# Start-up rework: constant loads moved to the sync queue, and the first weight splits interleaved with the first RMS norm

A Trainium2 kernel in raw Bass, reviewed for correctness before it was run.

## The reference

~~~python
import jax
import jax.numpy as jnp
from jax import lax
import numpy as np
D_MODEL = 2048
BATCH = 1
SEQ = 256
DEPTH = 2
N_HEADS = 32
HEAD_DIM = 64
SWA_KV_HEADS = 4
SWA_WINDOW = 128
Q_BLOCK = 128
NSA_KV_HEADS = 4
CMP_LEN = 32
CMP_STRIDE = 16
CMP_HIDDEN = 512
SEL_LEN = 64
SEL_TOPK = 16
NSA_WINDOW = 512
D_FF = 5632
CONV_WIDTH = 3
RMS_EPS = 1e-6
MASK_VALUE = -1e30
FORCE_VALUE = 1e30
N_MIXERS = 2
N_SWA_LAYERS = (DEPTH + 1) // 2
N_NSA_LAYERS = DEPTH // 2
SWA_IN = N_HEADS * HEAD_DIM + 2 * SWA_KV_HEADS * HEAD_DIM
NSA_IN = N_HEADS * HEAD_DIM + 6 * NSA_KV_HEADS * HEAD_DIM + 3 * N_HEADS
F32 = jnp.float32
kernel_name = 'hybrid_swa_sink_nsa_convffn'
def rmsnorm(x, g):
    xf = x.astype(F32)
    y = xf * lax.rsqrt(jnp.mean(xf * xf, axis=-1, keepdims=True) + RMS_EPS)
    return (y * g.astype(F32)).astype(x.dtype)
def alibi_slopes(n):
    return jnp.exp2(-8.0 * jnp.arange(1, n + 1, dtype=F32) / n)
def masked_softmax(s, valid):
    s = jnp.where(valid, s, MASK_VALUE)
    m = jnp.max(s, axis=-1, keepdims=True)
    e = jnp.where(valid, jnp.exp(s - m), 0.0)
    return e / jnp.maximum(jnp.sum(e, axis=-1, keepdims=True), 1e-30)
def swa_sink_attention(h, w_in, b_in, sinks, w_o, b_o):
    B, S, _ = h.shape
    G = N_HEADS // SWA_KV_HEADS
    nb = S // Q_BLOCK
    proj = h @ w_in + b_in
    q, k, v = jnp.split(proj, [N_HEADS * HEAD_DIM, (N_HEADS + SWA_KV_HEADS) * HEAD_DIM], axis=-1)
    q = q.reshape(B, nb, Q_BLOCK, SWA_KV_HEADS, G, HEAD_DIM).astype(F32) * HEAD_DIM ** -0.5
    k = k.reshape(B, nb, Q_BLOCK, SWA_KV_HEADS, HEAD_DIM).astype(F32)
    v = v.reshape(B, nb, Q_BLOCK, SWA_KV_HEADS, HEAD_DIM).astype(F32)
    def with_prev(t):
        prev = jnp.pad(t[:, :-1], ((0, 0), (1, 0), (0, 0), (0, 0), (0, 0)))
        return jnp.concatenate([prev, t], axis=2)
    kk, vv = with_prev(k), with_prev(v)
    s = jnp.einsum('bnqkgd,bnskd->bnkgqs', q, kk)
    dist = Q_BLOCK + jnp.arange(Q_BLOCK)[:, None] - jnp.arange(2 * Q_BLOCK)[None, :]
    band = (dist >= 0) & (dist < SWA_WINDOW)
    key_pos = jnp.arange(nb)[:, None] * Q_BLOCK - Q_BLOCK + jnp.arange(2 * Q_BLOCK)[None, :]
    valid = band[None] & (key_pos >= 0)[:, None, :]
    slopes = alibi_slopes(N_HEADS).reshape(SWA_KV_HEADS, G)
    s = s - slopes[:, :, None, None] * dist.astype(F32)
    s = jnp.where(valid[:, None, None], s, MASK_VALUE)
    sink = sinks.astype(F32).reshape(SWA_KV_HEADS, G)[:, :, None]
    m = jnp.maximum(jnp.max(s, axis=-1), sink)
    e = jnp.exp(s - m[..., None])
    p = e / (jnp.sum(e, axis=-1, keepdims=True) + jnp.exp(sink - m)[..., None])
    o = jnp.einsum('bnkgqs,bnskd->bnqkgd', p, vv).reshape(B, S, N_HEADS * HEAD_DIM).astype(h.dtype)
    return o @ w_o + b_o
def compress_blocks(kv, pe, w1, b1, w2, b2):
    B, S, G, Dh = kv.shape
    n_cmp = (S - CMP_LEN) // CMP_STRIDE + 1
    idx = jnp.arange(n_cmp)[:, None] * CMP_STRIDE + jnp.arange(CMP_LEN)[None, :]
    blk = kv[:, idx] + pe[None, None, :, None, :]
    blk = blk.transpose(0, 1, 3, 2, 4).reshape(B, n_cmp, G, CMP_LEN * Dh)
    return jax.nn.gelu(blk @ w1 + b1) @ w2 + b2
def cmp_sel_overlap(S):
    n_cmp = (S - CMP_LEN) // CMP_STRIDE + 1
    cs = np.arange(n_cmp) * CMP_STRIDE
    ss = np.arange(S // SEL_LEN) * SEL_LEN
    ov = (cs[:, None] < ss[None, :] + SEL_LEN) & (cs[:, None] + CMP_LEN > ss[None, :])
    return jnp.asarray(ov.astype(np.float32))
def nsa_attention(h, w_in, cmp_pe, cmp_w1, cmp_b1, cmp_w2, cmp_b2, w_o):
    B, S, _ = h.shape
    G = NSA_KV_HEADS
    R = N_HEADS // G
    HD = N_HEADS * HEAD_DIM
    KD = G * HEAD_DIM
    proj = h @ w_in
    splits = [HD + i * KD for i in range(7)]
    q, kc, vc, ks, vs, kw, vw, gate = jnp.split(proj, splits, axis=-1)
    q = q.reshape(B, S, G, R, HEAD_DIM).astype(F32) * HEAD_DIM ** -0.5
    def to_kv(t):
        return t.reshape(B, S, G, HEAD_DIM)
    k_cmp = compress_blocks(to_kv(kc), cmp_pe[0], cmp_w1[0], cmp_b1[0], cmp_w2[0], cmp_b2[0]).astype(F32)
    v_cmp = compress_blocks(to_kv(vc), cmp_pe[1], cmp_w1[1], cmp_b1[1], cmp_w2[1], cmp_b2[1]).astype(F32)
    n_cmp = k_cmp.shape[1]
    cmp_end = jnp.arange(n_cmp) * CMP_STRIDE + CMP_LEN - 1
    overlap = cmp_sel_overlap(S)
    n_sel = S // SEL_LEN
    topk = min(SEL_TOPK, n_sel)
    k_sel = to_kv(ks).astype(F32).reshape(B, n_sel, SEL_LEN, G, HEAD_DIM).transpose(0, 3, 1, 2, 4)
    v_sel = to_kv(vs).astype(F32).reshape(B, n_sel, SEL_LEN, G, HEAD_DIM).transpose(0, 3, 1, 2, 4)
    pad = ((0, 0), (NSA_WINDOW, 0), (0, 0), (0, 0))
    k_win = jnp.pad(to_kv(kw).astype(F32), pad)
    v_win = jnp.pad(to_kv(vw).astype(F32), pad)
    gates = jax.nn.sigmoid(gate.astype(F32)).reshape(B, S, G, R, 3)
    slopes = alibi_slopes(N_HEADS).reshape(G, R)
    bi = jnp.arange(B)[:, None, None, None]
    gi = jnp.arange(G)[None, :, None, None]
    sel_ids = jnp.arange(n_sel)
    sel_off = jnp.arange(SEL_LEN)
    win_off = jnp.arange(Q_BLOCK + NSA_WINDOW)
    q_idx = jnp.arange(Q_BLOCK)
    def query_block(c):
        t0 = c * Q_BLOCK
        t = t0 + q_idx
        qc = lax.dynamic_slice_in_dim(q, t0, Q_BLOCK, axis=1)
        gc = lax.dynamic_slice_in_dim(gates, t0, Q_BLOCK, axis=1)
        d_cmp = t[:, None] - cmp_end[None, :]
        s = jnp.einsum('bqgrd,bngd->bgrqn', qc, k_cmp) - slopes[:, :, None, None] * d_cmp.astype(F32)
        p_cmp = masked_softmax(s, d_cmp >= 0)
        o_cmp = jnp.einsum('bgrqn,bngd->bqgrd', p_cmp, v_cmp)
        imp = jnp.einsum('bgrqn,nj->bgqj', p_cmp, overlap)
        cur = t // SEL_LEN
        causal = sel_ids[None, :] <= cur[:, None]
        forced = (sel_ids[None, :] == 0) | (sel_ids[None, :] == cur[:, None]) | (sel_ids[None, :] == cur[:, None] - 1)
        score = jnp.where(forced, FORCE_VALUE, jnp.where(causal, imp, MASK_VALUE))
        _, top = lax.top_k(score, topk)
        kg = k_sel[bi, gi, top].reshape(B, G, Q_BLOCK, topk * SEL_LEN, HEAD_DIM)
        vg = v_sel[bi, gi, top].reshape(B, G, Q_BLOCK, topk * SEL_LEN, HEAD_DIM)
        pos = (top[..., None] * SEL_LEN + sel_off).reshape(B, G, Q_BLOCK, topk * SEL_LEN)
        blk_ok = jnp.repeat(top <= cur[None, None, :, None], SEL_LEN, axis=-1)
        d_sel = t[None, None, :, None] - pos
        valid_sel = (d_sel >= 0) & blk_ok
        s = jnp.einsum('bqgrd,bgqsd->bgrqs', qc, kg) - slopes[None, :, :, None, None] * d_sel[:, :, None].astype(F32)
        p = masked_softmax(s, valid_sel[:, :, None])
        o_sel = jnp.einsum('bgrqs,bgqsd->bqgrd', p, vg)
        kwc = lax.dynamic_slice_in_dim(k_win, t0, Q_BLOCK + NSA_WINDOW, axis=1)
        vwc = lax.dynamic_slice_in_dim(v_win, t0, Q_BLOCK + NSA_WINDOW, axis=1)
        d_win = q_idx[:, None] + NSA_WINDOW - win_off[None, :]
        key_pos = t0 - NSA_WINDOW + win_off
        valid_win = (d_win >= 0) & (d_win < NSA_WINDOW) & (key_pos >= 0)[None, :]
        s = jnp.einsum('bqgrd,bsgd->bgrqs', qc, kwc) - slopes[:, :, None, None] * d_win.astype(F32)
        p = masked_softmax(s, valid_win)
        o_win = jnp.einsum('bgrqs,bsgd->bqgrd', p, vwc)
        o = gc[..., 0:1] * o_cmp + gc[..., 1:2] * o_sel + gc[..., 2:3] * o_win
        return o.reshape(B, Q_BLOCK, HD)
    out = lax.map(query_block, jnp.arange(S // Q_BLOCK))
    out = out.transpose(1, 0, 2, 3).reshape(B, S, HD).astype(h.dtype)
    return out @ w_o
def causal_dwconv(a, w, b):
    S = a.shape[1]
    ap = jnp.pad(a, ((0, 0), (CONV_WIDTH - 1, 0), (0, 0)))
    y = b + ap[:, 0:S] * w[0]
    for kk in range(1, CONV_WIDTH):
        y = y + ap[:, kk:kk + S] * w[kk]
    return y
def conv_ffn(h, w_gate, w_up, conv_w, conv_b, w_down):
    a = causal_dwconv(h @ w_gate, conv_w, conv_b)
    return (jax.nn.silu(a) * (h @ w_up)) @ w_down
def setup_inputs(seed: int = 0) -> dict:
    key = jax.random.key(seed)
    ks = iter(jax.random.split(key, 32))
    def rnd(shape, scale):
        return jax.random.normal(next(ks), shape, jnp.float32) * scale
    HD = N_HEADS * HEAD_DIM
    return {
        'x': rnd((BATCH, SEQ, D_MODEL), 1.0),
        'norm_g': 1.0 + rnd((DEPTH, 4, D_MODEL), 0.02),
        'swa_w_in': rnd((N_SWA_LAYERS, D_MODEL, SWA_IN), D_MODEL ** -0.5),
        'swa_b_in': rnd((N_SWA_LAYERS, SWA_IN), 0.02),
        'swa_sinks': rnd((N_SWA_LAYERS, N_HEADS), 0.5),
        'swa_w_o': rnd((N_SWA_LAYERS, HD, D_MODEL), HD ** -0.5),
        'swa_b_o': rnd((N_SWA_LAYERS, D_MODEL), 0.02),
        'nsa_w_in': rnd((N_NSA_LAYERS, D_MODEL, NSA_IN), D_MODEL ** -0.5),
        'nsa_cmp_pe': rnd((N_NSA_LAYERS, 2, CMP_LEN, HEAD_DIM), 0.1),
        'nsa_cmp_w1': rnd((N_NSA_LAYERS, 2, CMP_LEN * HEAD_DIM, CMP_HIDDEN), (CMP_LEN * HEAD_DIM) ** -0.5),
        'nsa_cmp_b1': rnd((N_NSA_LAYERS, 2, CMP_HIDDEN), 0.02),
        'nsa_cmp_w2': rnd((N_NSA_LAYERS, 2, CMP_HIDDEN, HEAD_DIM), CMP_HIDDEN ** -0.5),
        'nsa_cmp_b2': rnd((N_NSA_LAYERS, 2, HEAD_DIM), 0.02),
        'nsa_w_o': rnd((N_NSA_LAYERS, HD, D_MODEL), HD ** -0.5),
        'ffn_w_gate': rnd((DEPTH, D_MODEL, D_FF), D_MODEL ** -0.5),
        'ffn_w_up': rnd((DEPTH, D_MODEL, D_FF), D_MODEL ** -0.5),
        'ffn_conv_w': rnd((DEPTH, CONV_WIDTH, D_FF), CONV_WIDTH ** -0.5),
        'ffn_conv_b': rnd((DEPTH, D_FF), 0.02),
        'ffn_w_down': rnd((DEPTH, D_FF, D_MODEL), D_FF ** -0.5),
    }
def reference(x, norm_g, swa_w_in, swa_b_in, swa_sinks, swa_w_o, swa_b_o,
              nsa_w_in, nsa_cmp_pe, nsa_cmp_w1, nsa_cmp_b1, nsa_cmp_w2, nsa_cmp_b2, nsa_w_o,
              ffn_w_gate, ffn_w_up, ffn_conv_w, ffn_conv_b, ffn_w_down):
    for i in range(DEPTH):
        g = norm_g[i]
        h = rmsnorm(x, g[0])
        j = i // N_MIXERS
        if i % N_MIXERS == 0:
            mix = swa_sink_attention(h, swa_w_in[j], swa_b_in[j], swa_sinks[j], swa_w_o[j], swa_b_o[j])
        else:
            mix = nsa_attention(h, nsa_w_in[j], nsa_cmp_pe[j], nsa_cmp_w1[j], nsa_cmp_b1[j],
                                nsa_cmp_w2[j], nsa_cmp_b2[j], nsa_w_o[j])
        x = x + rmsnorm(mix, g[1])
        h = rmsnorm(x, g[2])
        x = x + rmsnorm(conv_ffn(h, ffn_w_gate[i], ffn_w_up[i], ffn_conv_w[i], ffn_conv_b[i], ffn_w_down[i]), g[3])
    return x
_drawn_inputs = setup_inputs
def setup_inputs(seed=0):
    import zlib
    import numpy as np
    out = dict(_drawn_inputs(seed))
    spreads = {}
    factors = {'nsa_cmp_b1': 6.862, 'nsa_cmp_b2': 4.131, 'ffn_conv_b': 3.557}
    for name, (base, spread) in spreads.items():
        noise = np.random.default_rng([zlib.crc32(name.encode()), seed]).standard_normal(out[name].shape)
        drawn = base * np.exp(spread * noise) if base else spread * noise
        out[name] = jnp.asarray(drawn.astype(out[name].dtype))
    for name, factor in factors.items():
        out[name] = (out[name] * factor).astype(out[name].dtype)
    return out
~~~

## The kernel before

This version passed the check below.

Parts that the change does not touch are left out, as marked.

~~~python
from contextlib import ExitStack
import numpy as np
import concourse.bass as bass
from concourse import mybir
F32 = mybir.dt.float32
F32R = mybir.dt.float32r
ALU = mybir.AluOpType
ACT = mybir.ActivationFunctionType
P = 128
S = 256
D = 2048
F = 5632
HD = 64
NH = 32
GROUPS = 4
HPG = NH // GROUPS
KT = D // P
FT = F // P
UNIT = 512
UT = UNIT // P
NF = F // UNIT
CK = 2
CW = CK * UNIT
RING = 4
CH = KT // CK
CHF = FT // CK
WINDOW = 128
CMP_LEN, CMP_STRIDE = 32, 16
NC = (S - CMP_LEN) // CMP_STRIDE + 1
EPS = 1e-6
FAR = 1e30
NO_KEY = 1e20
CAUSAL = S // 2 * 3
TT = S // P
NP = 16
KV0, Q0, O0, FF0, DN0 = 0, 1, 5, 9, 31
KC1, KS1, KW1, WK1, WV1, Q1, O1, FF1, DN1 = 35, 36, 37, 38, 39, 40, 44, 48, 70
UNITS = 74
LAG = 3
# ... lines 40 to 42 left out
CHUNKS = first_chunk(UNITS)
# ... lines 44 to 54 left out
def build_program(nc, x, gains, stream, b_in, b_o, sinks, conv, pe, b1, w2, b2k, b2v, w_gates, out):
    with ExitStack() as ctx:
        def sb(name, shape, dt=F32, c=ctx):
            return c.enter_context(nc.sbuf_tensor(name, [P] + shape if isinstance(shape, list) else shape, dt))
        def sem(name):
            return ctx.enter_context(nc.semaphore(name))
        sets = [ctx.enter_context(nc.psum_tensor(f"set{i}", [P, UT, 512], F32)) for i in range(2)]
# ... lines 62 to 93 left out
        hold = ctx.enter_context(nc.sbuf_tensor("hold_h", [P, KT * 2 * S], F32R))
# ... lines 95 to 162 left out
        half_ready, evacuated = sem("half_ready"), sem("evacuated")
        const_in, late_in, filled = sem("const_in"), sem("late_in"), sem("filled")
        x_in = [sem(f"x_in{q}") for q in range(4)]
        prepared = sem("prepared")
        x_ready, sq_ready, sq_used, mean_ready = sem("x_ready"), sem("sq_ready"), sem("sq_used"), sem("mean_ready")
        root_ready, rnorm_ready = sem("root_ready"), sem("rnorm_ready")
# ... lines 169 to 174 left out
        probs_turned, turned_copied = sem("probs_turned"), sem("turned_copied")
        o_ready, o_hi_ready, o_read = sem("o_ready"), sem("o_hi_ready"), sem("o_read")
        cw_ready, conv_step, gate_ready = sem("cw_ready"), sem("conv_step"), sem("gate_ready")
        hid_f, hid_hi, hid_ready = sem("hid_f"), sem("hid_hi"), sem("hid_ready")
# ... lines 179 to 188 left out
        N_CONST = 11
        def items_before(layer, g=0):
            return (0 if layer == 0 else GROUPS * HPG) + g * len(attention_items(layer))
        def bias_before(layer):
            return 0 if layer == 0 else HPG + 3 * HPG
# ... lines 194 to 196 left out
            return (0 if layer == 0 else GROUPS * n_staged[0]) + n_staged[layer] * (g + 1)
        def set_of(u):
            if u in (KV0, KC1, KW1, WV1):
                return 1
            if Q0 <= u <= O0 or Q1 <= u <= O1 or u in (KS1, WK1):
                return 0
            base = next(b for b in (DN1, FF1, O1, DN0, FF0, O0) if u >= b)
            return (u - base) % 2
        def before_in_set(u):
            for v in range(u - 1, -1, -1):
                if set_of(v) == set_of(u):
                    return v
            return None
        block = ctx.enter_context(nc.Block())
        @block.sync
        def _(sp):
            for q in range(4):
                sp.dma_start(xT[:, q * 4:(q + 1) * 4, :], x[:, q * 4:(q + 1) * 4, :]).then_inc(x_in[q], 16)
            for s in range(RING):
                sp.dma_start(raw[:, s, :], stream[s]).then_inc(raw_in[s], 16)
            turns = stream.rearrange("(n s) p c -> n s p c", s=RING)
            with sp.Fori(0, CHUNKS // RING - 1) as n:
                for s in range(RING):
                    sp.wait_ge(lo_ready, n * RING + (s + 1))
                    sp.dma_start(raw[:, s, :], turns[n + 1, s]).then_inc(raw_in[s], 16)
            for c in range(CH):
                sp.wait_ge(out_ready, c + 1)
                sp.dma_start(out[:, c * CK:(c + 1) * CK, :], xT[:, c * CK:(c + 1) * CK, :]).then_inc(out_done, 16)
            sp.wait_ge(out_done, 16 * CH)
        @block.gpsimd
        def _(pool):
            nc.gpsimd.memset(ones[:], 1.0).then_inc(filled, 1)
            nc.gpsimd.memset(eps[:], EPS).then_inc(filled, 1)
            nc.gpsimd.memset(ident[:], 0.0).then_inc(filled, 1)
            pool.wait_ge(filled, 3)
            nc.gpsimd.affine_select(out=ident[:], in_=ident[:], compare_op=ALU.not_equal, fill=1.0, base=0,
                                    pattern=[[-1, P]], channel_multiplier=1).then_inc(filled, 1)
            pool_sem = [0]
            made = sem("made")
# ... lines 236 to 249 left out
            def bias_tables(layer):
# ... lines 251 to 254 left out
                for i in range(HPG):
                    slope = float(np.exp2(np.float32(-8.0 * (i + 1) / NH)))
                    step(nc.gpsimd.tensor_scalar(bias[:, i, :], dist[:], slope, 1.0, ALU.mult, ALU.mult))
                    causal(bias[:, i, :], layer == 0).then_inc(bias_ready, 1)
                if layer == 1:
# ... lines 260 to 262 left out
                    for i in range(HPG):
                        slope = float(np.exp2(np.float32(-8.0 * (i + 1) / NH)))
                        step(nc.gpsimd.tensor_scalar(bias_c[:, :, i, :], dist[:, 0:2 * NP].rearrange("p (t n) -> p t n", t=TT),
                                                     slope, 1.0, ALU.mult, ALU.mult))
                    nc.gpsimd.affine_select(out=bias_c[:], in_=bias_c[:], compare_op=ALU.is_ge, fill=FAR, base=1 - CMP_LEN,
                                            pattern=[[P, TT], [0, HPG], [-CMP_STRIDE, NP]],
# ... lines 269 to 278 left out
            def stage(layer, g):
# ... lines 280 to 288 left out
                else:
                    pool.wait_ge(exp_ready, before)
                    cp(sinks_g[:], sinks_sb[:, bass.ds(g * HPG, HPG)]).then_inc(staged, 1)
                    cp(neg_sinks_g[:], neg_sinks[:, bass.ds(g * HPG, HPG)]).then_inc(staged, 1)
                pool.wait_ge(o_ready, before)
                cp(v_g[:, 0, :, :], v_nat[:, 0, :, bass.ds(g * HD, HD)]).then_inc(v_staged, 1)
                if layer == 1:
                    nc.gpsimd.tensor_tensor(vc_g[:].rearrange("p a b d -> p (a b) d"),
                                            vc_rep[:, bass.ds(g * HD, HD)].unsqueeze(1).to_broadcast([P, HPG, HD]),
                                            own_head[:].unsqueeze(2).to_broadcast([P, HPG, HD]),
                                            ALU.mult).then_inc(v_staged, 1)
                    cp(v_g[:, 1, :, :], v_nat[:, 1, :, bass.ds(g * HD, HD)]).then_inc(v_staged, 1)
            for layer in range(2):
# ... lines 302 to 306 left out
                if layer == 0:
                    pool.wait_ge(prepared, 1)
                else:
                    pool.wait_ge(kc_ready, 1)
# ... lines 311 to 314 left out
                with pool.Fori(0, GROUPS - 1) as g:
                    for n, (i, kind) in enumerate(items):
                        if kind == "sel":
                            continue
                        pool.wait_ge(scores_read, g * len(items) + (items_before(layer) + n + 1))
                        pool.sem_inc(passed_pool, 1)
                        t = bias_c[:].rearrange("p a b n -> p (a b n)") if kind == "cmp" else bias[:, i, :]
                        nc.gpsimd.tensor_scalar(t, t, 0.25, 1.0, ALU.mult, ALU.mult).then_inc(bias_ready, 1)
                    stage(layer, g + 1)
                ff = FF0 if layer == 0 else FF1
                pool.wait_ge(chunk_used, first_chunk(ff))
                nc.gpsimd.tensor_copy(cw[:].rearrange("p a b -> p (a b)"), conv_sb[:, layer, 0, :]).then_inc(cw_ready, 1)
                with pool.Fori(1, NF) as f:
                    pool.wait_ge(conv_step, f * 3 + layer * 3 * NF)
                    nc.gpsimd.tensor_copy(cw[:].rearrange("p a b -> p (a b)"),
                                          conv_sb[:, layer, f, :]).then_inc(cw_ready, 1)
        @block.tensor
        def _(pe):
# ... lines 333 to 390 left out
            def attention(layer, u_q, g, last):
# ... lines 392 to 429 left out
                def outputs(s):
# ... lines 431 to 436 left out
                    if starts or kind == "swa" and i % 2 == 0:
                        pe.wait_ge(o_read, 1 + pairs + i // 2)
                    if starts:
                        rows = slice(i // 2 * 2 * NP, (i // 2 + 1) * 2 * NP)
# ... lines 441 to 463 left out
            def after_q0(layer):
                def after(c):
# ... lines 466 to 486 left out
                    for g in range(GROUPS):
                        o = ps_o[0:NC, g * HD:(g + 1) * HD]
                        for t in range(UT):
                            mm(o, cmp_h[:, 1, t, g * NC:(g + 1) * NC], w2v_sb[:, t, :], start=t == 0, stop=False)
                        ins = mm(o, ones[0:1, 0:NC], b2v_sb[0:1, :], start=False, stop=True)
                    pe.wait_ge(wg_ready, 1)
                    for tt in range(TT):
# ... lines 494 to 506 left out
            for layer in range(2):
# ... lines 508 to 530 left out
                def o_waits(c):
                    if c >= 6:
                        pe.wait_ge(o_read, 1 + 16 * layer + CK * c + 2)
                    elif c == 0:
                        pe.wait_ge(o_read, 1 + 16 * layer + 12)
                g = GROUPS - 1
                unit(o0, os_, waits=o_waits, tile_before=attention(layer, UT * (q0 + g + 1), g, True))
                for u in range(o0 + 1, o0 + 4):
                    unit(u, os_)
                postnorm(2 * layer)
                unit(ff, hs, waits=h_waits(2 * layer + 1), after_chunk=x_squares_after(2 * layer + 1))
                pe.wait_ge(root_ready, 4 * layer + 3)
                unit(ff + 1, hs)
                with pe.Fori(0, NF - 1) as f:
                    for u in (ff + 2, ff + 3):
                        unit(u, hs, lp=(f, 2 * CH, 2 * UT))
                def hid_waits(c):
                    if c % 2 == 0 and c // 2 >= NF - 2:
                        pe.wait_ge(hid_ready, NF * layer + c // 2 + 1)
                    elif c == 0:
                        pe.wait_ge(hid_ready, NF * layer + NF - 2)
                for u in range(dn, dn + 4):
                    unit(u, hid, waits=hid_waits if u == dn else None)
                postnorm(2 * layer + 1)
        @block.scalar
        def _(act):
            A = nc.scalar.activation
            consts = ((g_sb, gains), (conv_sb, conv), (b_in_sb, b_in), (b_o_sb, b_o),
                      (sinks_sb, sinks.partition_broadcast(P)), (b1_sb, b1))
            for dst, src in consts:
                act.dma_start(dst[:], src).then_inc(const_in, 16)
            for h in range(2):
                half_p = slice(h * HD, (h + 1) * HD)
                act.dma_start(pe_sb[half_p], pe).then_inc(const_in, 16)
                act.dma_start(b2k_sb[half_p, :], b2k).then_inc(const_in, 16)
            act.dma_start(b2v_sb[0:1, :], b2v).then_inc(const_in, 16)
            def split(g0, more=0, turn=0):
                slot = g0 % RING
                act.wait_ge(raw_in[slot], turn + 16 * (g0 // RING + 1))
                if g0 >= RING:
                    act.wait_ge(chunk_used, more + (g0 - RING + 1))
                A(whi[:, slot, :], raw[:, slot, :], ACT.Copy).then_inc(hi_ready, 1)
            def loop_terms(lp):
                return (lp[0] * lp[1], lp[0] * (lp[1] // RING * 16), lp[0] * lp[2]) if lp else (0, 0, 0)
            def unit_first_half(u, lp=None, bias_of=None, scale=1.0, width=S):
                more, _, more_e = loop_terms(lp)
                n = CHF if (DN0 <= u < DN0 + 4 or u >= DN1) else CH
                act.wait_ge(chunk_used, more + (first_chunk(u) + n))
                st = set_of(u)
                if bias_of is None:
                    if scale == 1.0:
                        A(half[:, st, :, 0:width], sets[st][:, :, 0:width], ACT.Copy).then_inc(half_ready, UT)
                    else:
                        for t in range(UT):
# ... lines 585 to 589 left out
            def unit(u, evac, lp=None, done=RING):
# ... lines 591 to 593 left out
                last = u == UNITS - 1
                for c in range(done, n + (0 if last else RING - 1)):
                    split(g0 + c, more, turn)
                evac()
                if not last:
                    split(g0 + n + RING - 1, more, turn)
            def finish_norm(mean, k):
                A(spare[:], eps[:], ACT.Sqrt)
                act.wait_ge(mean_ready, k + 1)
                A(root[:], mean, ACT.Sqrt, bias=eps[:], scale=1.0 / D).then_inc(root_ready, 1)
            def x_squares(n, q):
                if q >= 2:
                    act.wait_ge(sq_used, 3 * n + q - 1)
                A(sq_sum[:] if q % 2 else squares[:], xT[:, q * 4:(q + 1) * 4, :], ACT.Square).then_inc(sq_ready, 1)
            def first_norm():
                for q in range(4):
                    act.wait_ge(x_in[q], 16)
                    x_squares(0, q)
                act.wait_ge(filled, 4)
                finish_norm(ps_mean_x[0], 0)
                for q in range(4):
                    act.wait_ge(hf_ready, q + 1)
                    A(hs[:, q * 4:(q + 1) * 4, 0:S], half[:, q % 2], ACT.Copy).then_inc(h_hi_ready, 1)
            def prenorm(n, gain, u):
                g0 = first_chunk(u)
                for c in range(CH):
                    act.wait_ge(x_ready, CH * (n - 1) + c + 1)
                    for kt in range(c * CK, (c + 1) * CK):
                        ins = A(hs[:, kt, 0:S], xT[:, kt, :], ACT.Copy, scale=g_sb[:, gain, kt:kt + 1])
                    ins.then_inc(h_hi_ready, 1)
                    if c % 2:
                        x_squares(n, c // 2)
                        for ahead in ((), (4,), (5,), (6, 7))[c // 2]:
                            split(g0 + ahead)
            def y_evac(u, n, k, bias_of=None):
                def evac():
                    st = set_of(u)
                    if k < 3 or bias_of is not None:
                        unit_first_half(u, None, bias_of)
# ... lines 633 to 646 left out
            def attention(layer, g, last):
                items = attention_items(layer)
                ib = items_before(layer) + g * len(items)
                pairs = 16 * layer + 4 * g
                at = attention_slots(layer, last)
# ... lines 652 to 660 left out
                def exponents(s):
# ... lines 662 to 669 left out
                    for t in range(TT):
                        cols = slice(ends[t], ends[t + 1])
                        ins = A(probs[:, s % LAG, cols], scored[:, b, cols], ACT.Exp, bias=neg_max[:, b, t:t + 1],
                                scale=-1.0, accum_out=sums[:, b, t:t + 1])
# ... lines 674 to 681 left out
                def step(tile):
                    for s in at[tile]:
                        if s == 0:
                            act.wait_ge(staged, staged_after(layer, g))
                        o = s - LAG - 2
                        if o >= 0 and items[o][0] % 2 == 1 and items[o][1] in ("swa", "win"):
                            pair_high(o)
                        if LAG <= s < len(items) + LAG:
                            copy_turned(s - LAG)
                        if s < len(items):
                            exponents(s)
                return step
            def attention_unit(u, evac, step, lp=None):
                more, turn, _ = loop_terms(lp)
                g0 = first_chunk(u)
                for tile in range(CH * UT):
                    step(tile)
                    if tile >= UT and tile % UT == 0:
                        split(g0 + RING + tile // UT - 1, more, turn)
                evac()
                split(g0 + CH + RING - 1, more, turn)
            for g in range(RING):
                split(g)
            act.wait_ge(const_in, 16 * N_CONST)
            for layer in range(2):
                q0, o0, ff, dn = ((Q0, O0, FF0, DN0), (Q1, O1, FF1, DN1))[layer]
                if layer == 0:
                    first_norm()
                    unit(KV0, lambda: unit_first_half(KV0, bias_of=lambda t: b_in_sb[:, 16 + t:17 + t]))
                else:
                    prenorm(2, 4, KC1)
                    def kc_evac():
                        finish_norm(ps_mean_x[2], 4)
                        act.dma_start(wg_raw[:], w_gates).then_inc(late_in, 16)
                        act.dma_start(w2k_sb[:, :, 0:HD], w2[:, 0]).then_inc(late_in, 16)
                        act.dma_start(w2k_sb[:, :, HD:P], w2[:, 0]).then_inc(late_in, 16)
                        act.dma_start(w2v_sb[:], w2[:, 1]).then_inc(late_in, 16)
                        unit_first_half(KC1)
                    unit(KC1, kc_evac, done=CH)
                    for n, u in enumerate((KS1, KW1)):
                        unit(u, lambda u=u: unit_first_half(u))
                        act.wait_ge(block_built, n + 1)
                        A(blocks[n][:, :, 0, :], block_f[:], ACT.Copy).then_inc(block_hi, 1)
                        if n == 0:
                            act.wait_ge(late_in, 64)
                            A(wg_split[:, :, 0, :], wg_raw[:], ACT.Copy).then_inc(wg_hi, 1)
                    for n, u in enumerate((WK1, WV1)):
# ... lines 729 to 733 left out
                def after_values():
# ... lines 735 to 743 left out
                    for par in range(2):
                        hp = slice(par * HD, (par + 1) * HD)
                        ins = A(kc_all[hp].rearrange("p (g a n) -> p g a n", g=GROUPS, a=2)[:, :, par, 0:NC],
                                ps_turned[hp, 0:GROUPS * NC].rearrange("p (g n) -> p g n", g=GROUPS),
                                ACT.Identity, bias=b2k_sb[hp])
                    ins.then_inc(kc_ready, 1)
                    act.wait_ge(gate_dot, 1)
# ... lines 751 to 756 left out
                def q_evac(u, lp=None):
                    if layer == 1:
                        return lambda: unit_first_half(u, lp)
                    if lp is None:
                        return lambda: unit_first_half(u, lp, scale=-HD ** -0.5, bias_of=lambda t: b_q[:, t:t + 1])
                    return lambda: unit_first_half(
                        u, lp, scale=-HD ** -0.5, bias_of=lambda t: b_q[:, bass.ds(lp[0] * UT + (UT + t), 1)])
                if layer == 0:
                    act.wait_ge(prepared, 1)
                def q0_evac():
                    after_values()
# ... lines 768 to 772 left out
                with act.Fori(0, GROUPS - 1) as g:
                    lp = (g, CH, UT)
                    attention_unit(q0 + 1, q_evac(q0 + 1, lp), attention(layer, g, False), lp)
                bias_of = (lambda k: lambda t: b_o_sb[:, k * UT + t:k * UT + t + 1]) if layer == 0 else lambda k: None
                n = 2 * layer
                attention_unit(o0, y_evac(o0, n, 0, bias_of(0)), attention(layer, GROUPS - 1, True))
# ... lines 779 to 782 left out
                def ffn_pair(ff, lp, f, first=False):
# ... lines 784 to 790 left out
                    for c in range(RING, CH):
                        split(g0 + c, more, turn)
                    act.wait_ge(conv_step, f * 3 + (3 * NF * layer + 3))
                    A(gate[:], gate[:], ACT.Silu).then_inc(gate_ready, 1)
                    for c in range(CH, CH + RING - 1):
                        split(g0 + c, more, turn)
                    unit_first_half(ff + 1, lp)
                    split(g0 + CH + RING - 1, more, turn)
                    act.wait_ge(hid_f, f + (NF * layer + 1))
                    A(hid[:, bass.ds(f * UT, UT), 0:S], gate[:], ACT.Copy).then_inc(hid_hi, 1)
                ffn_pair(ff, None, 0, True)
                with act.Fori(0, NF - 1) as f:
                    ffn_pair(ff + 2, (f, 2 * CH, 2 * UT), f + 1)
                for k in range(4):
                    unit(dn + k, y_evac(dn + k, n + 1, k))
                finish_norm(ps_mean, 4 * layer + 3)
        @block.vector
        def _(dve):
            V = nc.vector
            dve.wait_ge(const_in, 16 * N_CONST)
            V.tensor_scalar(b_q[:], b_in_sb[:, 0:16], -HD ** -0.5, None, ALU.mult).then_inc(o_read, 1)
            V.tensor_scalar(neg_sinks[:], sinks_sb[:], -1.0, None, ALU.mult).then_inc(prepared, 1)
            def split(g0, more=0):
                slot = g0 % RING
                dve.wait_ge(hi_ready, more + (g0 + 1))
                V.tensor_tensor(wlo[:, slot, :], raw[:, slot, :], whi[:, slot, :].bitcast(F32),
                                ALU.subtract).then_inc(lo_ready, 1)
            def loop_terms(lp):
                return (lp[0] * lp[1], lp[0] * lp[2]) if lp else (0, 0)
            def unit(u, evac, lp=None, done=RING):
                more, _ = loop_terms(lp)
                n = CHF if (DN0 <= u < DN0 + 4 or u >= DN1) else CH
                g0 = first_chunk(u)
                last = u == UNITS - 1
                for c in range(done, n + (0 if last else RING - 1)):
                    split(g0 + c, more)
                evac()
                if not last:
                    split(g0 + n + RING - 1, more)
            def add_halves(u, dst, lp=None, scale=None, width=S):
                _, more_e = loop_terms(lp)
                st = set_of(u)
                for t in range(UT):
                    dve.wait_ge(half_ready, more_e + (UT * u + t + 1))
                    b, h = sets[st][:, t, width:2 * width], half[:, st, t, 0:width]
                    if scale is None:
                        ins = V.tensor_tensor(dst(t), h, b, ALU.add)
                    else:
                        ins = V.scalar_tensor_tensor(dst(t), b, scale, h, ALU.mult, ALU.add)
                    ins.then_inc(evacuated, 1)
            def finish_norm(k):
                dve.wait_ge(root_ready, k + 1)
                V.reciprocal(rnorm[:], root[:]).then_inc(rnorm_ready, 1)
                dve.wait_ge(rnorm_ready, k + 1)
            def first_norm():
                n, gain = 0, 0
                finish_norm(0)
                def scaled(q):
                    for t in range(UT):
                        ins = V.scalar_tensor_tensor(half[:, q % 2, t, :], xT[:, q * 4 + t, :],
                                                     g_sb[:, gain, q * 4 + t:q * 4 + t + 1], rnorm[:], ALU.mult, ALU.mult)
                    ins.then_inc(hf_ready, 1)
                def low(q):
                    dve.wait_ge(h_hi_ready, 4 * n + q + 1)
                    V.tensor_tensor(hs[:, q * 4:(q + 1) * 4, S:2 * S], half[:, q % 2],
                                    hs[:, q * 4:(q + 1) * 4, 0:S].bitcast(F32), ALU.subtract).then_inc(h_ready, 1)
                scaled(0)
                scaled(1)
                for q in range(4):
                    low(q)
                    if q + 2 < 4:
                        dve.wait_ge(h_ready, 4 * n + q + 1)
                        scaled(q + 2)
            def row_of_r(tiles):
                return rnorm[:].unsqueeze(1).to_broadcast([P, tiles, S])
            def low_of_h(n, gain, c):
                dve.wait_ge(h_hi_ready, 4 + CH * (n - 1) + (c + 1))
                for kt in range(c * CK, (c + 1) * CK):
                    ins = V.scalar_tensor_tensor(hs[:, kt, S:2 * S], xT[:, kt, :], g_sb[:, gain, kt:kt + 1],
                                                 hs[:, kt, 0:S].bitcast(F32), ALU.mult, ALU.subtract)
                ins.then_inc(h_ready, 1)
            def norms(n, gain, u=None):
                dve.wait_ge(y_scaled, 12 * n + 4)
                finish_norm(2 * n + 1)
                for c in range(CH):
                    part = slice(c * CK, (c + 1) * CK)
                    V.tensor_tensor(y[:, part, :], y[:, part, :], row_of_r(CK), ALU.mult).then_inc(y_scaled, 1)
                    if u is not None and c >= 1:
                        low_of_h(n + 1, gain + 1, c - 1)
# ... lines 880 to 882 left out
                    if u is not None:
                        for ahead in {5: (4,), 7: (5,)}.get(c, ()):
                            split(first_chunk(u) + ahead)
                if u is not None:
                    low_of_h(n + 1, gain + 1, CH - 1)
                    split(first_chunk(u) + 6)
                    split(first_chunk(u) + 7)
            def times_r(u, t, k):
                dve.wait_ge(evacuated, UT * (u + 1))
                V.tensor_tensor(t, t, row_of_r(t.shape[1]), ALU.mult).then_inc(summed, 1)
                dve.wait_ge(summed, k)
            def y_evac(u, n, k):
                def evac():
# ... lines 896 to 903 left out
                    for t in range(UT):
                        if k == 3:
                            dve.wait_ge(y_sq_ready, 7 * n + 3 + (t + 1))
                        kt = k * UT + t
                        ins = V.tensor_scalar(y[:, kt, :], y[:, kt, :], g_sb[:, 2 * n + 1, kt:kt + 1], None, ALU.mult)
                    ins.then_inc(y_scaled, 1)
                return evac
            def attention(layer, g, last):
                items = attention_items(layer)
                ib = items_before(layer) + g * len(items)
                at = attention_slots(layer, last)
                tb = 8 * GROUPS * layer + g * HPG
# ... lines 916 to 945 left out
                def normalize(s):
# ... lines 947 to 949 left out
                    if kind == "cmp":
# ... lines 951 to 956 left out
                        gates_c = gates_g[:].rearrange("p t (h k) -> p t h k", k=3)[:, :, :, 0]
                        V.tensor_tensor(sum_c[:], sum_c[:], gates_c, ALU.mult).then_inc(cmp_step, 1)
                        dve.wait_ge(cmp_step, g * 6 + 6)
                        V.tensor_tensor(probs_c[:], probs_c[:], sum_c[:].unsqueeze(3).to_broadcast([P, TT, HPG, NP]),
                                        ALU.mult).then_inc(probs_ready, 1)
                        return
                    tot = sums
# ... lines 964 to 971 left out
                    for t in range(TT):
                        e = probs[:, s % LAG, ends[t]:ends[t + 1]]
                        r = recip[:, b, t:t + 1]
                        if kind == "swa":
                            ins = V.tensor_scalar(e, e, r, None, ALU.mult)
                        else:
                            c = 3 * i + which[kind]
                            ins = V.tensor_scalar(e, e, r, gates_g[:, t, c:c + 1], ALU.mult, ALU.mult)
                    ins.then_inc(probs_ready, 1)
                def pair_low(s):
# ... lines 982 to 984 left out
                    V.tensor_tensor(at_pair[:, S:2 * S], ps_o[:, 0:S], at_pair[:, 0:S].bitcast(F32),
                                    ALU.subtract).then_inc(o_read, 1)
                def step(tile):
                    for s in at[tile]:
                        o = s - LAG - 2
                        if o >= 0 and items[o][0] % 2 == 1 and items[o][1] in ("swa", "win"):
                            pair_low(o)
                        if s < len(items):
                            add_bias(s)
                        if 1 <= s < len(items) + 1:
                            normalize(s - 1)
                return step
            def attention_unit(u, evac, step, lp=None):
                more, _ = loop_terms(lp)
                g0 = first_chunk(u)
                for tile in range(CH * UT):
                    step(tile)
                    if tile >= UT and tile % UT == 1:
                        split(g0 + RING + tile // UT - 1, more)
                evac()
                split(g0 + CH + RING - 1, more)
            def duplicate(which):
                for j in range(GROUPS):
                    src = k_raw[(j % 2) * HD:(j % 2) * HD + HD, which, j // 2, :]
                    for h in range(2):
                        ins = V.tensor_copy(k_dup[h * HD:(h + 1) * HD, which, j, :], src)
                ins.then_inc(k_dup_ready, 1)
            def build_blocks(n):
                for j in range(GROUPS):
                    hp = (j % 2) * HD
                    for par in range(2):
                        a = kc_raw[hp:hp + HD, n, j // 2, par:par + 1]
                        kv = bass.AP(tensor=a.tensor, offset=a.offset, ap=[a.ap[0], [2, KT], [CMP_STRIDE, NC]])
                        emb = pe_sb[hp:hp + HD, n, par:CMP_LEN:2].unsqueeze(2).to_broadcast([HD, KT, NC])
                        ins = V.tensor_tensor(block_f[par * HD:(par + 1) * HD, :, j * NC:(j + 1) * NC], kv, emb, ALU.add)
                ins.then_inc(block_built, 1)
            for g in range(RING):
                split(g)
            for layer in range(2):
                q0, o0, ff, dn = ((Q0, O0, FF0, DN0), (Q1, O1, FF1, DN1))[layer]
                if layer == 0:
                    for q in range(4):
                        dve.wait_ge(x_in[q], 16)
                    first_norm()
                    unit(KV0, lambda: add_halves(KV0, lambda t: (k_raw if t < 2 else v_raw)[:, 0, t % 2, :]))
                    dve.wait_ge(evacuated, UT * (KV0 + 1))
                    duplicate(0)
                else:
                    def kc_evac():
                        finish_norm(4)
                        add_halves(KC1, lambda t: kc_raw[:, t // 2, t % 2, :])
                    unit(KC1, kc_evac, done=CH)
                    times_r(KC1, kc_raw[:].rearrange("p a b s -> p (a b) s"), 1)
                    build_blocks(0)
                    for n, u in enumerate((KS1, KW1)):
                        unit(u, lambda: add_halves(u, lambda t: (k_raw if t < 2 else v_raw)[:, n, t % 2, :]))
# ... lines 1041 to 1052 left out
                    for n, u in enumerate((WK1, WV1)):
                        w = GROUPS * NC
                        def evac():
                            for t in range(UT):
# ... lines 1057 to 1059 left out
                                st = set_of(u)
                                V.scalar_tensor_tensor(cmp_z[:, t, :], sets[st][:, t, w:2 * w], b1_sb[:, n, t:t + 1],
                                                       half[:, st, t, 0:w], ALU.add, ALU.add).then_inc(evacuated, 1)
                        unit(u, evac)
                def q_dst(t):
                    return qg[:, t, :]
                def q_evac(u, lp):
# ... lines 1067 to 1075 left out
                    for t in range(UT):
                        dve.wait_ge(q_summed, more_e + (UT * (u - q0) + t + 1))
                        V.scalar_tensor_tensor(qg[:, t, :], half[:, st, t, :], -HD ** -0.5, rnorm[:],
                                               ALU.mult, ALU.mult).then_inc(evacuated, 1)
                def q0_evac():
                    if layer == 1:
                        dve.wait_ge(rnorm_turned, 1)
                        dve.wait_ge(kc_ready, 1)
                        V.tensor_scalar(neg_r[:], ps_turned[:, S:2 * S].rearrange("p (t c) -> p t c", t=TT)[:, :, 0],
                                        -1.0, None, ALU.mult).then_inc(neg_r_ready, 1)
                        dve.wait_ge(gate_exp, 1)
                        V.tensor_scalar(gates[:], gates[:], 1.0, None, ALU.add).then_inc(gate_plus, 1)
# ... lines 1088 to 1100 left out
                def ffn_pair(ff, lp, f, first=False):
# ... lines 1102 to 1111 left out
                    dve.wait_ge(evacuated, more_e + UT * (ff + 1))
                    V.tensor_tensor(gate_in[:, :, 2:], gate_in[:, :, 2:], row_of_r(UT), ALU.mult).then_inc(ffn_scaled, 1)
                    dve.wait_ge(ffn_scaled, scaled + 1)
                    dve.wait_ge(cw_ready, f + (NF * layer + 1))
# ... lines 1116 to 1133 left out
                    dve.wait_ge(evacuated, more_e + UT * (ff + 2))
                    V.tensor_tensor(up[:, :, 2:], up[:, :, 2:], row_of_r(UT), ALU.mult).then_inc(ffn_scaled, 1)
                    dve.wait_ge(ffn_scaled, scaled + 2)
                    dve.wait_ge(gate_ready, f + (NF * layer + 1))
                    V.tensor_tensor(gate[:], gate[:], up[:, :, 2:], ALU.mult).then_inc(hid_f, 1)
                    dve.wait_ge(hid_hi, f + (NF * layer + 1))
                    V.tensor_tensor(hid[:, bass.ds(f * UT, UT), S:2 * S], gate[:],
# ... lines 1141 to 1148 left out
def kernel(**a):
# ... lines 1150 to 1188 left out
    for name, v in arrays.items():
        arrays[name] = v = np.ascontiguousarray(v)
        args[name] = nc.dram_tensor(f"in_{name}", v.shape, mybir.dt.from_np(v.dtype), kind="ExternalInput").ap()
    out = nc.dram_tensor("out_y", [P, KT, S], F32, kind="ExternalOutput").ap()
# ... lines 1193 to 1197 left out
~~~

## The change

The start of the kernel is reordered so that ACT's squares and root of the first RMS norm no longer sit behind the constant loads and all of the first four weight splits. The eleven constant loads leave the ACT queue and are issued by SP between the ring loads: the norm gains after the first weight chunk, the rest after the fourth. ACT squares `x` as soon as it lands and performs its four high-part splits around the square root. DVE spreads its four low-part splits through `first_norm` and waits for the constants only when it first needs them.

~~~diff
--- before.py
+++ after.py
@@ -211,10 +211,18 @@
         @block.sync
         def _(sp):
             for q in range(4):
                 sp.dma_start(xT[:, q * 4:(q + 1) * 4, :], x[:, q * 4:(q + 1) * 4, :]).then_inc(x_in[q], 16)
+            consts = [(g_sb[:], gains), (conv_sb[:], conv), (b_in_sb[:], b_in), (b_o_sb[:], b_o),
+                      (sinks_sb[:], sinks.partition_broadcast(P)), (b1_sb[:], b1), (b2v_sb[0:1, :], b2v)]
+            for h in range(2):
+                half_p = slice(h * HD, (h + 1) * HD)
+                consts += [(pe_sb[half_p], pe), (b2k_sb[half_p, :], b2k)]
+            assert len(consts) == N_CONST
             for s in range(RING):
                 sp.dma_start(raw[:, s, :], stream[s]).then_inc(raw_in[s], 16)
+                for dst, src in (consts[0:1], [], [], consts[1:])[s]:
+                    sp.dma_start(dst, src).then_inc(const_in, 16)
             turns = stream.rearrange("(n s) p c -> n s p c", s=RING)
             with sp.Fori(0, CHUNKS // RING - 1) as n:
                 for s in range(RING):
                     sp.wait_ge(lo_ready, n * RING + (s + 1))
@@ -554,17 +562,8 @@
                 postnorm(2 * layer + 1)
         @block.scalar
         def _(act):
             A = nc.scalar.activation
-            consts = ((g_sb, gains), (conv_sb, conv), (b_in_sb, b_in), (b_o_sb, b_o),
-                      (sinks_sb, sinks.partition_broadcast(P)), (b1_sb, b1))
-            for dst, src in consts:
-                act.dma_start(dst[:], src).then_inc(const_in, 16)
-            for h in range(2):
-                half_p = slice(h * HD, (h + 1) * HD)
-                act.dma_start(pe_sb[half_p], pe).then_inc(const_in, 16)
-                act.dma_start(b2k_sb[half_p, :], b2k).then_inc(const_in, 16)
-            act.dma_start(b2v_sb[0:1, :], b2v).then_inc(const_in, 16)
             def split(g0, more=0, turn=0):
                 slot = g0 % RING
                 act.wait_ge(raw_in[slot], turn + 16 * (g0 // RING + 1))
                 if g0 >= RING:
@@ -608,10 +607,13 @@
             def first_norm():
                 for q in range(4):
                     act.wait_ge(x_in[q], 16)
                     x_squares(0, q)
+                split(0)
                 act.wait_ge(filled, 4)
                 finish_norm(ps_mean_x[0], 0)
+                for g in range(1, RING):
+                    split(g)
                 for q in range(4):
                     act.wait_ge(hf_ready, q + 1)
                     A(hs[:, q * 4:(q + 1) * 4, 0:S], half[:, q % 2], ACT.Copy).then_inc(h_hi_ready, 1)
             def prenorm(n, gain, u):
@@ -699,15 +701,13 @@
                     if tile >= UT and tile % UT == 0:
                         split(g0 + RING + tile // UT - 1, more, turn)
                 evac()
                 split(g0 + CH + RING - 1, more, turn)
-            for g in range(RING):
-                split(g)
-            act.wait_ge(const_in, 16 * N_CONST)
             for layer in range(2):
                 q0, o0, ff, dn = ((Q0, O0, FF0, DN0), (Q1, O1, FF1, DN1))[layer]
                 if layer == 0:
                     first_norm()
+                    act.wait_ge(const_in, 16 * N_CONST)
                     unit(KV0, lambda: unit_first_half(KV0, bias_of=lambda t: b_in_sb[:, 16 + t:17 + t]))
                 else:
                     prenorm(2, 4, KC1)
                     def kc_evac():
@@ -806,11 +806,8 @@
                 finish_norm(ps_mean, 4 * layer + 3)
         @block.vector
         def _(dve):
             V = nc.vector
-            dve.wait_ge(const_in, 16 * N_CONST)
-            V.tensor_scalar(b_q[:], b_in_sb[:, 0:16], -HD ** -0.5, None, ALU.mult).then_inc(o_read, 1)
-            V.tensor_scalar(neg_sinks[:], sinks_sb[:], -1.0, None, ALU.mult).then_inc(prepared, 1)
             def split(g0, more=0):
                 slot = g0 % RING
                 dve.wait_ge(hi_ready, more + (g0 + 1))
                 V.tensor_tensor(wlo[:, slot, :], raw[:, slot, :], whi[:, slot, :].bitcast(F32),
@@ -843,8 +840,12 @@
                 V.reciprocal(rnorm[:], root[:]).then_inc(rnorm_ready, 1)
                 dve.wait_ge(rnorm_ready, k + 1)
             def first_norm():
                 n, gain = 0, 0
+                split(0)
+                dve.wait_ge(const_in, 16 * N_CONST)
+                V.tensor_scalar(b_q[:], b_in_sb[:, 0:16], -HD ** -0.5, None, ALU.mult).then_inc(o_read, 1)
+                V.tensor_scalar(neg_sinks[:], sinks_sb[:], -1.0, None, ALU.mult).then_inc(prepared, 1)
                 finish_norm(0)
                 def scaled(q):
                     for t in range(UT):
                         ins = V.scalar_tensor_tensor(half[:, q % 2, t, :], xT[:, q * 4 + t, :],
@@ -854,11 +855,14 @@
                     dve.wait_ge(h_hi_ready, 4 * n + q + 1)
                     V.tensor_tensor(hs[:, q * 4:(q + 1) * 4, S:2 * S], half[:, q % 2],
                                     hs[:, q * 4:(q + 1) * 4, 0:S].bitcast(F32), ALU.subtract).then_inc(h_ready, 1)
                 scaled(0)
+                split(1)
                 scaled(1)
                 for q in range(4):
                     low(q)
+                    if q < 2:
+                        split(q + 2)
                     if q + 2 < 4:
                         dve.wait_ge(h_ready, 4 * n + q + 1)
                         scaled(q + 2)
             def row_of_r(tiles):
@@ -1017,10 +1021,8 @@
                         kv = bass.AP(tensor=a.tensor, offset=a.offset, ap=[a.ap[0], [2, KT], [CMP_STRIDE, NC]])
                         emb = pe_sb[hp:hp + HD, n, par:CMP_LEN:2].unsqueeze(2).to_broadcast([HD, KT, NC])
                         ins = V.tensor_tensor(block_f[par * HD:(par + 1) * HD, :, j * NC:(j + 1) * NC], kv, emb, ALU.add)
                 ins.then_inc(block_built, 1)
-            for g in range(RING):
-                split(g)
             for layer in range(2):
                 q0, o0, ff, dn = ((Q0, O0, FF0, DN0), (Q1, O1, FF1, DN1))[layer]
                 if layer == 0:
                     for q in range(4):
~~~

## The check

The check is the build for the chip, then a run in the instruction-level simulator with its race detector on. The run must end, and the outputs must be finite and agree with the reference within bounds. The ways it can end:

A. it passes
B. a data race: two accesses to the same memory (SBUF, PSUM or DRAM) that nothing orders, a PSUM bank conflict among them
C. a semaphore race: a wait that different increments can meet, or an increment or clear that is not ordered with a wait and can change what the wait sees
D. deadlock or hang: instructions wait on each other for ever, whether the build finds the cycle, the simulator stops, or the run times out
E. NaN or inf turns up in an output or on the way
F. wrong values: finite, but they differ from the reference by more than the check allows
G. a read of memory that was never written or still holds another tile's data, or an access out of bounds
H. the build refuses the kernel: no space, an operand or instruction that the hardware rules do not allow, or a check of the builder such as low-precision accumulation
I. the chip stops the program with an error

## The review, before the run

**Constant loads, `const_in`.** The new list holds 7 entries plus 2 × 2 from the `h` loop, which is 11. This matches `N_CONST = 11` and is asserted. `(consts[0:1], [], [], consts[1:])[s]` issues 1 + 0 + 0 + 10 = 11, each once. Both visible waits ask for the full 176, so arrival order does not matter although all the loads share one semaphore. Inside `block.sync` the name `pe` is still the DRAM argument, because only `block.tensor` shadows it. Destinations and sources are unchanged, and SP and ACT are both HWDGE issuers.

**Readers of the constants.**
- DVE waits for 176 before `b_q`, `neg_sinks` and the first `g_sb` read in `scaled(0)`. The earlier `split(0)` touches only `raw`, `whi` and `wlo`.
- ACT now waits after `first_norm()`. Before that it reads `xT`, `raw`, `eps`, the mean and `half`, none of which is a constant load. `b_in_sb` is first read in the KV0 evacuation, after the wait.
- Pool reads `sinks_sb` and `neg_sinks` behind `pool.wait_ge(prepared, 1)`, and DVE raises `prepared` after its own wait. Pool reads `conv_sb` only after `chunk_used` reaches the FFN.
- PE reads `b2v_sb` in layer 1, long after those chains.

**Deadlock at start-up: the place deserving the least trust.** ACT runs squares 0 to 3, `split(0)`, root, splits 1 to 3, then the four `hs` copies. DVE runs `split(0)`, constants, reciprocal, `scaled(0)`, `split(1)`, `scaled(1)`, `low(0)`, `split(2)`, `scaled(2)`, `low(1)`, `split(3)` and the rest.
- ACT squares 2 and 3 wait for `sq_used` 1 and 2. PE raises these from `sq_ready` and the `ones` tile, with no need of DVE.
- DVE `split(0)` waits for `hi_ready` ≥ 1, which needs only squares, `raw_in[0]` and ACT.
- ACT's root waits for `mean_ready`, from PE. DVE's `finish_norm(0)` then gets `root_ready` ≥ 1.
- DVE `split(1)` waits for `hi_ready` ≥ 2, which ACT gives after its root without waiting for `hf_ready`.
- ACT's first `hs` copy waits for `hf_ready` ≥ 1, which `scaled(0)` raises before `split(1)`. `low(0)` then gets `h_hi_ready` ≥ 1.
- `split(2)` and `split(3)` need `hi_ready` 3 and 4, which ACT has raised before its first copy.

No cycle appears. One would need PE to wait for weights or `prepared` ahead of the squares' matmuls. That part of PE is not shown, but such a wait would have no purpose there.

**Counts for the ring.** Both engines still perform splits 0, 1, 2, 3 in order. `unit(KV0, …)` with `done=RING` continues at 4. `hi_ready` and `lo_ready` therefore have the same totals. SP's `lo_ready` waits and the `Fori` terms are unaffected, and SP refills a slot only after both engines have read it.

**Reuse of `half`.** `low(q)` reads `half[:, q % 2]`. The following `dve.wait_ge(h_ready, 4 * n + q + 1)` still precedes `scaled(q + 2)`. The inserted `split` touches other buffers and does not raise `h_ready`.

**`b_q`, `o_read`, `prepared`.** There is still one increment each at start-up, ahead of any attention increment on DVE. ACT still waits for `prepared` before it uses `b_q`. The offset of 1 in PE's `o_read` waits holds.

**Aliasing.** The old code kept all four split slots and the constants alive through the squares. Sharing storage among them would already have failed. The mean in PSUM is read before `root_ready`, and KV0's matmuls depend on `h_ready`, which follows it.

**Numerics and initialisation.** The same operations run on the same operands. `eps` is still guarded by `filled` ≥ 4. Copy moving around Square and Sqrt changes no value. `first_norm` is called only for layer 0.

Chances: A 93%, B 2%, C 1%, D 2%, E 0.3%, F 0.5%, G 0.7%, H 0.4%, I 0.1%.

Forecast: A

## The result

The version passed the check.

## Which parts matter

Each of these was run through the same check:

- the change without its part at lines 558 to 614 (from `consts = ((g_sb, gains), (conv_sb, conv), (b_in_sb, b_in), (b_o_sb, b_`) of the kernel before: failed with a data race ("RaceCondition: Single-core race (core 0) / WRITE(g_sb) without proper synchronization with prior op WRITE(g_sb) that updates const_in to 16, but this WRITE only waited on const_in >= 0. Both are SDMA packets (numbered per (queue, engine) ring, over the whole run, in the order their producers registered them): prior is packets on HWDGE queue of Activation (qActDynamicHW) engines 0,1,2,3,4,5,6,7,8,9,10,11,12,13,14,15 (#0 on engine 0); current is packets on HWDGE queue of SP (qSPDynamicHW) engines 0,1,2,3,4,5,6,7,8,9,10,11,12,13,14,15 (#5 on engine 0): diff")
- the change without its part at lines 810 to 812 (from `dve.wait_ge(const_in, 16 * N_CONST)`) of the kernel before: failed with a data race ("RaceCondition: Single-core race (core 0) / WRITE(b_q) without proper synchronization with prior op WRITE(b_q) which is DVE instruction #1, but this WRITE is only synchronized with DVE instructions through #0. / Prior Instruction I-10646 : DVE TensorScalarPtr wait:S[const_in]>=176 out=[dt.float32@b_q_set:[[16, 128], [1, 16]]] in=[dt.float32@b_in_sb_set:[[20, 128], [1, 16]], -0.125] op0=AluOpType.mult reverse0=False op1=AluOpType.bypass reverse1=False apply_transpose=False is_tensor_scalar_addr=False is_scalar_tensor_tensor=False is_tensor_tensor_scan=Fals")
- the change without its part at lines 847 to 858 (from `finish_norm(0)`) of the kernel before: failed with a data race ("RaceCondition: Single-core race (core 0) / READ(g_sb) without proper synchronization with prior op WRITE(g_sb) that updates const_in to 16, but this READ only waited on const_in >= 0. The prior op is SDMA packets on HWDGE queue of SP (qSPDynamicHW) engines 0,1,2,3,4,5,6,7,8,9,10,11,12,13,14,15 (#5 on engine 0). / Prior Instruction I-57 :  SP DMACopy out=[dt.float32@g_sb_set:[[128, 128], [1, 128]]] in=[dt.float32@in_gains_set:[[128, 128], [1, 128]]] queue=qSPDynamicHW mode=Copy oob_is_err=True cce_op=AluOpType.bypass single_packet=False ant_dge_precooked=")

## Why

The change moves work between queues without adding or losing any of it. Three runs with a part left out show where that balance is tight.

**One issuer for the constants.** SP's list holds 7 + 2 × 2 = 11 entries, guarded by `assert len(consts) == N_CONST`. The selector `(consts[0:1], [], [], consts[1:])[s]` issues 1 + 0 + 0 + 10 of them. With the change's part at lines 558 to 614 left out, ACT kept its old loads beside SP's. That run failed on a second `WRITE(g_sb)`, one from `qActDynamicHW` and one from `qSPDynamicHW`. By count, `const_in` could then have reached 352, so 176 would no longer have meant that every load had landed.

**The wait ahead of the first reader.** All eleven loads share `const_in`, so only the total 176 says that a given one has landed. DVE now meets `dve.wait_ge(const_in, 16 * N_CONST)` after `split(0)`, which touches only `raw`, `whi` and `wlo`. It still comes before `b_q`, `neg_sinks` and `scaled(0)`. With lines 847 to 858 left unchanged, the run failed on `READ(g_sb)` that "only waited on const_in >= 0". ACT's own wait moved behind `first_norm()`, where the lines shown read no constant. It stands ahead of KV0's evacuation, which reads `b_in_sb`.

**One writer of `b_q` and `neg_sinks`.** With the old DVE prologue kept (lines 810 to 812), the run failed on a second `WRITE(b_q)`. Both writes were on DVE, so the detector did not accept program order on one engine as ordering them. Each copy also raises `o_read` or `prepared`, so a kept duplicate would have shifted the leading 1 in PE's `1 + pairs + i // 2`. That run stopped at the race, so the shift was not run.

**The interleaved splits.** After its four squares ACT does `split(0)`, the root, splits 1 to 3, then the copies into `hs`. DVE does `split(0)`, the constants, `finish_norm(0)`, `scaled(0)`, `split(1)`, `scaled(1)`, then `low(q)` with `split(2)` and `split(3)` between.
- DVE's `split(1)` needs `hi_ready` ≥ 2, and ACT raises it before its first wait on `hf_ready`.
- Suppose ACT did splits 1 to 3 after the copies. Its copy for `q = 1` would wait for `hf_ready` ≥ 2, ahead of `split(1)`. DVE raises that in `scaled(1)`, behind its own `split(1)`, which would wait for ACT. Neither could move. Not run.
- On SP the constants are issued before the refill `Fori`. Suppose they stood after it. SP would wait there for `lo_ready` ≥ 2, ahead of the loads. DVE raises that in `split(1)`, behind its wait for those loads. Not run.

**Ring totals.** Both engines still do splits 0 to 3 once, in order, and `unit(KV0, ...)` starts at `done=RING`. The `more` and `turn` terms and SP's `lo_ready` waits therefore keep their meaning.

**Buffers in the norm.** `dve.wait_ge(h_ready, 4 * n + q + 1)` still stands between `low(q)` and `scaled(q + 2)`, which share `half[:, q % 2]`. The added splits do not raise `h_ready`.

**Not settled.** The parts at lines 558 to 614 and 847 to 858 also hold splits, ACT's 0 to 3 and DVE's 0 and 1, so those two runs lacked them; both stopped at the races quoted. No run shown changed only the order of the splits or only ACT's wait. Part of PE's stream is left out. The passing run shows that the whole schedule ends with accepted values and that the race detector raised nothing, not which step makes it so. No run shown says whether the start became faster.

## On a chip

The pass leaves speed on a chip open; nothing shown measures it, and the Trainium skill's "DMA: Bandwidth & Descriptors" says that DMAs issued from SP and ACT run on the same 16 engines, so the choice of issuing queue adds no bandwidth; what the loads' later place in the order is worth was not measured. Waiting for the whole 176 fits that page's account, in which each load adds 16 in all and an intermediate count does not say which bytes have landed.

## The review in hindsight

The forecast was right. The deciding step was the start-up trace, above all "which ACT gives after its root without waiting for `hf_ready`", together with the count of eleven loads and the list of each constant's first readers. The part-left-out runs bear out two of its points directly: the DVE wait ahead of the first `g_sb` read, and the single start-up computation of `b_q`, which the review counts by its increment.

One step is thin. For PE the review says that a wait on weights or `prepared` ahead of the squares' matmuls "would have no purpose there". That argues from purpose, not from a line, although those PE lines are left out above and the review says so. It also counted SP's loads without stating that ACT's are gone, although the diff shows that they are; the first of those runs shows that keeping them is a race.

## What to carry to other kernels

When loads move to another queue, check three things: the old issue is gone, every load is issued once, and a wait for the full count stands ahead of each first reader on each engine, either on that engine or on another whose later semaphore it waits for. A leftover load or a leftover set-up instruction that nothing orders against its copy is a write-write race even when both copies write the same values, and in the run above that held for two writes on one engine. When work is interleaved across two engines, write both orders side by side and check for each wait that the instruction that meets it does not stand, directly or through a third engine, behind a wait for something that the waiting engine does only later.
